# A change to a kernel

A Trainium2 kernel in Tile. Each change is traced through the code before it is run; then its result is given, and at the end why.

## The reference

~~~python
import math
import jax, jax.numpy as jnp
from jax import lax
import numpy as np
D_MODEL = 1024
BATCH = 1
SEQ = 1024
DEPTH = 1
D_CONV_BR = D_MODEL
CONV_A_WIDTH = 3
SSM_EXPAND = 2
D_SSM = SSM_EXPAND * D_MODEL
SSM_HEAD_DIM = 64
SSM_HEADS = D_SSM // SSM_HEAD_DIM
SSM_GROUPS = 4
HEADS_PER_GROUP = SSM_HEADS // SSM_GROUPS
SSM_STATE = 128
SSM_CONV_WIDTH = 4
SSM_CHUNK = 128
D_XBC = D_SSM + 2 * SSM_GROUPS * SSM_STATE
SPLIT_SIZES = (
    D_CONV_BR,
    D_CONV_BR,
    D_CONV_BR,
    D_CONV_BR,
    D_SSM,
    D_XBC,
    SSM_HEADS,
    D_MODEL,
    D_MODEL,
)
N_IN = sum(SPLIT_SIZES)
DEEPNORM_ALPHA = (2 * DEPTH) ** 0.25
DEEPNORM_BETA = (8 * DEPTH) ** -0.25
LN_EPS = 1e-5
RMS_EPS = 1e-5
DT_MIN = 1e-3
DT_MAX = 1e-1
A_INIT_MIN = 1.0
A_INIT_MAX = 16.0
kernel_name = "hybrid_shortconv_ssd_gated_merge_deepnorm"
def layer_norm(x, g, b):
    xf = x.astype(jnp.float32)
    mu = jnp.mean(xf, axis=-1, keepdims=True)
    var = jnp.mean(jnp.square(xf - mu), axis=-1, keepdims=True)
    return ((xf - mu) * lax.rsqrt(var + LN_EPS) * g + b).astype(x.dtype)
def causal_depthwise_conv(x, w):
    k = w.shape[0]
    return lax.conv_general_dilated(
        x, w[:, None, :].astype(x.dtype), window_strides=(1,), padding=[(k - 1, 0)],
        dimension_numbers=("NWC", "WIO", "NWC"), feature_group_count=x.shape[-1])
def gated_group_rmsnorm(y, z, g):
    h = (y * jax.nn.silu(z)).astype(jnp.float32)
    hg = h.reshape(*h.shape[:-1], SSM_GROUPS, -1)
    hg = hg * lax.rsqrt(jnp.mean(jnp.square(hg), axis=-1, keepdims=True) + RMS_EPS)
    return (hg.reshape(h.shape) * g).astype(y.dtype)
def ssd_chunked(x, dt, a, b_mat, c_mat):
    bsz, seq = x.shape[0], x.shape[1]
    q = SSM_CHUNK
    nc = seq // q
    g, r, p, n = SSM_GROUPS, HEADS_PER_GROUP, SSM_HEAD_DIM, SSM_STATE
    x = x.astype(jnp.float32)
    dt = dt.astype(jnp.float32)
    xd = (x * dt[..., None]).reshape(bsz, nc, q, g, r, p)
    a_cum = jnp.cumsum((dt * a).reshape(bsz, nc, q, g, r), axis=2)
    bc = b_mat.astype(jnp.float32).reshape(bsz, nc, q, g, n)
    cc = c_mat.astype(jnp.float32).reshape(bsz, nc, q, g, n)
    causal = jnp.tril(jnp.ones((q, q), dtype=bool))
    seg = a_cum[:, :, :, None] - a_cum[:, :, None, :]
    decay_in = jnp.exp(jnp.where(causal[:, :, None, None], seg, -jnp.inf))
    cb = jnp.einsum("bclgn,bcsgn->bclsg", cc, bc)
    y_diag = jnp.einsum("bclsgr,bcsgrp->bclgrp", cb[..., None] * decay_in, xd)
    decay_to_end = jnp.exp(a_cum[:, :, -1:] - a_cum)
    chunk_states = jnp.einsum("bcsgn,bcsgrp->bcgrpn", bc, xd * decay_to_end[..., None])
    chunk_decay = jnp.exp(a_cum[:, :, -1])
    def step(state, inp):
        dec, new = inp
        return state * dec[..., None, None] + new, state
    init = jnp.zeros((bsz, g, r, p, n), jnp.float32)
    _, prev = lax.scan(step, init, (jnp.moveaxis(chunk_decay, 1, 0), jnp.moveaxis(chunk_states, 1, 0)))
    prev = jnp.moveaxis(prev, 0, 1)
    y_off = jnp.einsum("bclgn,bcgrpn->bclgrp", cc, prev) * jnp.exp(a_cum)[..., None]
    return (y_diag + y_off).reshape(bsz, seq, SSM_HEADS * p)
def setup_inputs(seed: int = 0) -> dict:
    key = jax.random.key(seed)
    ks = jax.random.split(key, 20)
    f32 = jnp.float32
    nrm = lambda k, shape, s: jax.random.normal(k, shape, f32) * s
    x = jax.random.normal(ks[0], (BATCH, SEQ, D_MODEL), f32)
    ln_in_g = 1.0 + nrm(ks[1], (D_MODEL,), 0.02)
    ln_in_b = nrm(ks[2], (D_MODEL,), 0.02)
    w_in = nrm(ks[3], (DEPTH, D_MODEL, N_IN), D_MODEL ** -0.5)
    conv_a_w = nrm(ks[4], (DEPTH, CONV_A_WIDTH, D_CONV_BR), CONV_A_WIDTH ** -0.5)
    w_a_out = nrm(ks[5], (DEPTH, D_CONV_BR, D_MODEL), DEEPNORM_BETA * D_CONV_BR ** -0.5)
    conv_s_w = nrm(ks[6], (DEPTH, SSM_CONV_WIDTH, D_XBC), SSM_CONV_WIDTH ** -0.5)
    conv_s_b = nrm(ks[7], (DEPTH, D_XBC), 0.01)
    u = jax.random.uniform(ks[8], (DEPTH, SSM_HEADS), f32)
    dt0 = jnp.exp(u * (math.log(DT_MAX) - math.log(DT_MIN)) + math.log(DT_MIN))
    dt_bias = dt0 + jnp.log(-jnp.expm1(-dt0))
    a_log = jnp.log(jax.random.uniform(ks[9], (DEPTH, SSM_HEADS), f32, A_INIT_MIN, A_INIT_MAX))
    d_skip = 1.0 + nrm(ks[10], (DEPTH, SSM_HEADS), 0.1)
    norm_s_g = 1.0 + nrm(ks[11], (DEPTH, D_SSM), 0.02)
    w_s_out = nrm(ks[12], (DEPTH, D_SSM, D_MODEL), DEEPNORM_BETA * D_SSM ** -0.5)
    w_o = nrm(ks[13], (DEPTH, D_MODEL, D_MODEL), DEEPNORM_BETA * D_MODEL ** -0.5)
    ln_g = 1.0 + nrm(ks[14], (DEPTH, D_MODEL), 0.02)
    ln_b = nrm(ks[15], (DEPTH, D_MODEL), 0.02)
    return {"x": x, "ln_in_g": ln_in_g, "ln_in_b": ln_in_b, "w_in": w_in,
            "conv_a_w": conv_a_w, "w_a_out": w_a_out, "conv_s_w": conv_s_w, "conv_s_b": conv_s_b,
            "dt_bias": dt_bias, "a_log": a_log, "d_skip": d_skip, "norm_s_g": norm_s_g,
            "w_s_out": w_s_out, "w_o": w_o, "ln_g": ln_g, "ln_b": ln_b}
def reference(x, ln_in_g, ln_in_b, w_in, conv_a_w, w_a_out, conv_s_w, conv_s_b,
              dt_bias, a_log, d_skip, norm_s_g, w_s_out, w_o, ln_g, ln_b):
    bsz, seq = x.shape[0], x.shape[1]
    offsets = np.cumsum(SPLIT_SIZES)[:-1].tolist()
    bc_split = [D_SSM, D_SSM + SSM_GROUPS * SSM_STATE]
    h = layer_norm(x, ln_in_g, ln_in_b)
    for i in range(DEPTH):
        proj = h @ w_in[i]
        u, b_gate, c_gate, z_a, z_s, xbc, dt_raw, g_a, g_s = jnp.split(proj, offsets, axis=-1)
        y_a = jax.nn.silu(z_a) * b_gate * causal_depthwise_conv(c_gate * u, conv_a_w[i])
        y_a = y_a @ w_a_out[i]
        xbc = jax.nn.silu(causal_depthwise_conv(xbc, conv_s_w[i]) + conv_s_b[i])
        xs, bs, cs = jnp.split(xbc, bc_split, axis=-1)
        dt = jax.nn.softplus(dt_raw.astype(jnp.float32) + dt_bias[i].astype(jnp.float32))
        a = -jnp.exp(a_log[i].astype(jnp.float32))
        xs_h = xs.reshape(bsz, seq, SSM_HEADS, SSM_HEAD_DIM)
        y_s = ssd_chunked(xs_h, dt, a,
                          bs.reshape(bsz, seq, SSM_GROUPS, SSM_STATE),
                          cs.reshape(bsz, seq, SSM_GROUPS, SSM_STATE))
        y_s = y_s + (xs_h.astype(jnp.float32) * d_skip[i].astype(jnp.float32)[:, None]).reshape(bsz, seq, D_SSM)
        y_s = gated_group_rmsnorm(y_s.astype(h.dtype), z_s, norm_s_g[i]) @ w_s_out[i]
        mixed = jax.nn.sigmoid(g_a) * y_a + jax.nn.sigmoid(g_s) * y_s
        out = mixed @ w_o[i]
        h = layer_norm(DEEPNORM_ALPHA * h + out, ln_g[i], ln_b[i])
    return h
_drawn_inputs = setup_inputs
def setup_inputs(seed=0):
    import zlib
    import numpy as np
    out = dict(_drawn_inputs(seed))
    spreads = {}
    factors = {'conv_s_b': 8.0, 'd_skip': 4.519, 'norm_s_g': 8.0, 'ln_g': 2.878, 'ln_b': 2.865}
    for name, (base, spread) in spreads.items():
        noise = np.random.default_rng([zlib.crc32(name.encode()), seed]).standard_normal(out[name].shape)
        drawn = base * np.exp(spread * noise) if base else spread * noise
        out[name] = __import__('jax').numpy.asarray(drawn.astype(out[name].dtype))
    for name, factor in factors.items():
        out[name] = (out[name] * factor).astype(out[name].dtype)
    return out
~~~

## The kernel

This version passes the check below. Parts that the changes do not touch are left out, as marked.

~~~python
from contextlib import ExitStack
import concourse.bass as bass
import concourse.tile as tile
from concourse import mybir
from concourse._compat import with_exitstack
F32 = mybir.dt.float32
F32R = mybir.dt.float32r
AF = mybir.ActivationFunctionType
ALU = mybir.AluOpType
PSUM = bass.MemoryType.PSUM
P = 128
L = 1024
D = 1024
KT = D // P
HALF = 512
NCH = 8
H = 32
G = 4
HD = 64
HG = 4
ALPHA = 2.0 ** 0.25
EPS = 1e-5
T_U, T_B, T_C, T_ZA, T_ZS, T_X, T_BM, T_CM, T_GA, T_GS = 0, 8, 16, 24, 32, 48, 64, 68, 72, 80
C_CW, C_CB, C_CA, C_LG, C_LB, C_NG, C_D = 0, 96, 120, 144, 152, 160, 176
@with_exitstack
def trunk_kernel(ctx: ExitStack, tc: tile.TileContext, x, w_in, w_dt, w_a, w_s, w_o, par, con,
                 dt_bias, a_log, ln_in_g, ln_in_b, ln_g, ln_b, out):
    nc = tc.nc
    V, S, Gp, PE, SP = nc.vector, nc.scalar, nc.gpsimd, nc.tensor, nc.sync
    def dram(name, n):
        return [tc.dram_tile([P, L], F32, name=f"{name}{j}") for j in range(n)]
    yag_d, sgs_d, sga_d, ya_d, res_d = (dram(n, KT) for n in ("yag_d", "sgs_d", "sga_d", "ya_d", "res_d"))
    xg_d, gat_d, zs_d = ([tc.dram_tile([P, 4, L], F32, name=f"{n}{g}") for g in range(G)] for n in ("xg_d", "gat_d", "zs_d"))
    bc_d = [tc.dram_tile([P, 2, L], F32, name=f"bc_d{g}") for g in range(G)]
    cum_d = tc.dram_tile([H, L], F32, name="cum_d")
    ecum_d = tc.dram_tile([H, L], F32, name="ecum_d")
    ssq_d = [tc.dram_tile([1, L], F32, name=f"ssq_d{g}") for g in range(G)]
    rst_d = [tc.dram_tile([1, L], F32, name=f"rst_d{g}") for g in range(G)]
    cst = ctx.enter_context(tc.tile_pool(name="cst", bufs=1))
    con_t = cst.tile([P, 512], F32, name="con_t")
    ident, upper, slow, ones = (con_t[:, i * P:(i + 1) * P] for i in range(4))
    par_t = cst.tile([P, 192], F32, name="par_t")
    def pc(col):
        return par_t[:, col:col + 1]
    eps_t = cst.tile([P, 1], F32, name="eps_t")
    V.memset(eps_t, EPS)
    mv_t = cst.tile([P, NCH, 2], F32, name="mv_t")
    rs_t = cst.tile([P, NCH], F32, name="rs_t")
    nb_t = cst.tile([P, NCH], F32, name="nb_t")
    dt_t = cst.tile([P, H, NCH], F32, name="dt_t")
    cum_t = cst.tile([P, H, NCH], F32, name="cum_t")
    dte_t = cst.tile([P, H, NCH], F32, name="dte_t")
    cdec_t = cst.tile([P, H, NCH], F32, name="cdec_t")
    def rsqrt(pool, r, v, n, tag):
        ve = pool.tile([P, n], F32, tag=tag + "a", name=tag + "a")
        q = pool.tile([P, n], F32, tag=tag + "b", name=tag + "b")
        S.activation(q, v, AF.Sqrt, bias=eps_t, scale=1.0)
        V.tensor_scalar(ve, v, EPS, -0.5, ALU.add, ALU.mult)
        V.reciprocal(r, q)
        if n == 1:
            V.scalar_tensor_tensor(q, r, ve, r, ALU.mult, ALU.mult)
        else:
            V.tensor_tensor(q, r, r, ALU.mult)
            V.tensor_tensor(q, q, ve, ALU.mult)
        V.scalar_tensor_tensor(r, q, 1.5, r, ALU.add, ALU.mult)
    def finish_stats(pool, st, mv, rs, nb, tag):
        V.bn_aggr(mv, st)
        rsqrt(pool, rs, mv[:, 1:2], 1, tag)
        V.scalar_tensor_tensor(nb, mv[:, 0:1], -1.0, rs, ALU.mult, ALU.mult)
    def sub_split(lo, full, hi, eng):
        return eng.tensor_tensor(lo, full, hi.bitcast(F32), ALU.subtract)
    def flat(t):
        return t.rearrange("p k f -> p (k f)")
    hp = tc.alloc_tile_pool(name="hp", bufs=1, side="right", reuse_waits="tile")
    ap = ctx.enter_context(tc.tile_pool(name="A", bufs=1, reuse_waits="tile"))
    pa = ctx.enter_context(tc.tile_pool(name="PA", bufs=1, space=PSUM, reuse_waits="tile"))
    est = tc.alloc_tile_pool(name="E", bufs=1, reuse_waits="tile")
    def unit(i, name):
        return hp.tile([P, 2, HALF], F32R, tag=f"q{i}", name=name)
    def full_unit(i, name):
        return hp.tile([P, L], F32, tag=f"q{i}", name=name)
    def otile(name):
        return ap.tile([P, L], F32, tag="O", name=name, bufs=4)
    def cv(name):
        return ap.tile([P, L], F32, tag="cv", name=name, bufs=2)
    def rawt(name):
        return ap.tile([P, HALF], F32, tag="raw", name=name, bufs=8)
    def bank(tag, name):
        return pa.tile([P, HALF], F32, tag=tag, name=name, bufs={"U": 2, "yy": 2}.get(tag, 1))
    B = {}
    PLACE = {"t2": 0, "t1": 1, "t3": 2, "t4": 3}
    def b_unit(n, k):
        i = 4 * k + PLACE[n] if n in PLACE else 16 + 4 * ("b11", "b21", "b22").index(n) + k
        B[n, k] = unit(i, f"{n}_{k}")
        return B[n, k]
    POST = [16 + k for k in range(4)] + [20 + k for k in range(4)]
    POST += [4 * k + PLACE[n] for n in ("t2", "t1", "t3", "t4") for k in range(4)] + [24 + k for k in range(4)]
    n_post = [0]
    def post_unit(name):
        n_post[0] += 1
        return unit(POST[(n_post[0] - 1) % 28], name)
    PROD = {1: ("a11", "b11"), 2: ("a12", "b21"), 3: ("s4", "b22"), 4: ("a22", "t4"),
            5: ("s1", "t1"), 6: ("s2", "t2"), 7: ("s3", "t3")}
    def xp(i):
        return ("cv", T_X + 2 * i, T_X + 2 * i + 1)
    def zp(i):
        return ("zs", T_ZS + 2 * i, T_ZS + 2 * i + 1)
# ... lines 108 to 110 left out
    EARLY = 3
# ... lines 112 to 118 left out
    NP = len(pairs)
    assert NP == 44
    items = [("p", p, j) for p in range(EARLY) for j in (1, 2)]
# ... lines 122 to 126 left out
    items.append(late)
    items += [("a", j, kh) for j in range(KT) for kh in range(2)]
    items += [("s", g, j) for g in range(G) for j in range(KT)]
    LA, LF = 3, 5
    raws, s1s, ops = {}, {}, {}
    def fetch(n):
        if n >= len(items) or items[n][:2] in raws or items[n] in raws:
            return
        kind, i, j = items[n]
        if kind == "p":
            blocks = {}
            for w in ("a11", "a12", "a21", "a22"):
                k0 = (int(w[2]) - 1) * HALF
                r = est.tile([P, HALF], F32, name=f"e{i}_{w}") if i < 2 else rawt(f"raw{i}_{w}")
                SP.dma_start(r, w_in[pairs[i][int(w[1])], :, k0:k0 + HALF])
                blocks[w] = r
            raws[kind, i] = blocks
        else:
            r = rawt(f"raw_{kind}{i}_{j}")
            SP.dma_start(r, w_a[i, :, j * HALF:(j + 1) * HALF] if kind == "a" else
                         w_s[4 * i + j // 2, :, j % 2 * HALF:(j % 2 + 1) * HALF])
            raws[items[n]] = r
    def combine(p):
        if p in s1s:
            return
        r = raws["p", p]
        s1 = est.tile([P, HALF], F32, name=f"es1_{p}") if p < 2 else ap.tile([P, HALF], F32, tag="s1", name=f"s1_{p}")
        Gp.tensor_tensor(s1, r["a21"], r["a22"], ALU.add)
        Gp.tensor_tensor(r["a21"], r["a11"], r["a21"], ALU.subtract)
        Gp.tensor_tensor(r["a11"], s1, r["a11"], ALU.subtract)
        Gp.tensor_tensor(r["a12"], r["a12"], r["a11"], ALU.subtract)
        s1s[p] = {"s1": s1, "s3": r["a21"], "s2": r["a11"], "s4": r["a12"]}
    def prep(n, eng=None):
        if n >= len(items) or n in ops:
            return None
        fetch(n)
        kind, i, j = items[n]
        if kind == "p":
            which = PROD[j][0]
            if which[0] == "s":
                combine(i)
                src = s1s[i][which]
            else:
                src = raws["p", i][which]
        else:
            src = raws[items[n]]
        hi = ap.tile([P, 4, P], F32R, tag="whi", name=f"whi{kind}{i}_{j}", bufs=LA + 1)
        if eng is None:
            S.activation(flat(hi), src, AF.Copy)
        else:
            eng.tensor_copy(flat(hi), src)
        lo = ap.tile([P, 4, P], F32R, tag="wlo", name=f"wlo{kind}{i}_{j}", bufs=LA + 1)
        ops[n] = hi, lo
        return sub_split(flat(lo), src, flat(hi), V)
    xs = []
    for s in range(NCH):
        xt = full_unit(s, f"x{s}")
        SP.dma_start(xt, x[s * P:(s + 1) * P, :])
        xs.append(xt)
        if s == 3:
            SP.dma_start(con_t, con)
            SP.dma_start(par_t, par)
            wdt_raw = rawt("wdt_raw")[:, :KT * H].rearrange("p (k h) -> p k h", k=KT)
            SP.dma_start(wdt_raw, w_dt)
            fetch(0)
    db_t, al_t = (cdec_t.rearrange("p h c -> p (h c)")[:, i * H:(i + 1) * H] for i in range(2))
    SP.dma_start(db_t, dt_bias.partition_broadcast(P))
    SP.dma_start(al_t, a_log.partition_broadcast(P))
    wdt = est.tile([P, KT, 2 * H], F32R, name="wdt")
    warm = rawt("warm")
# ... lines 197 to 199 left out
    for i in range(7):
        PE.matmul(wps, lhsT=warm[:, :P], rhs=warm, start=True, stop=True)
    last = {}
    def q(eng, f):
        if eng in last:
            with tc.issue_after(last[eng].ins):
                ins = f()
        else:
            ins = f()
        last[eng] = ins
        return ins
    lst = {}
    def stats(s, i):
        if i == 0:
            lst[s] = cst.tile([P, 2, 6], F32, tag="lst", name=f"lst{s}", bufs=2)
        q(V, lambda: V.bn_stats(lst[s][:, i, :], xs[s][:, i * HALF:(i + 1) * HALF]))
        if i == 1:
            q(V, lambda: V.bn_aggr(mv_t[:, s, :], lst[s]))
    def factors(s, between=lambda: None):
        ss = slice(s, s + 2)
        ve, r0 = (cst.tile([P, 2], F32, tag=f"ln{i}", name=f"ln{i}_{s}") for i in range(2))
# ... lines 221 to 228 left out
        q(V, lambda: V.scalar_tensor_tensor(nb_t[:, ss], mv_t[:, ss, 0], -1.0, r, ALU.mult, ALU.mult))
    def norm(s, eng):
        xt, r, nb = xs[s], rs_t[:, s:s + 1], nb_t[:, s:s + 1]
        if eng is V:
            q(V, lambda: V.tensor_scalar(xt, xt, r, nb, ALU.mult, ALU.add))
        else:
            q(S, lambda: S.activation(xt, xt, AF.Identity, bias=nb, scale=r))
    hf = [{}, {}]
    def evac(hf_i, k, ps):
        if k % 4 not in hf[hf_i]:
            hf[hf_i][k % 4] = full_unit(8 + 2 * (k % 4) + hf_i, f"hf{hf_i}{k % 4}")
        full = hf[hf_i][k % 4][:, k // 4 * HALF:(k // 4 + 1) * HALF]
        q(S, lambda: S.activation(full, ps, AF.Identity, bias=pc(C_LB + k), scale=pc(C_LG + k)))
        name = {(0, 0): "b11", (0, 1): "b21", (1, 1): "b22"}.get((hf_i, k // 4))
        if name:
            u = b_unit(name, k % 4)
            q(V, lambda: V.tensor_copy(u[:, 0, :], full))
            q(V, lambda: sub_split(u[:, 1, :], full, u[:, 0, :], V))
# ... lines 247 to 281 left out
    def second_half():
        order = (0, 4, 1, 5, 2, 6, 3, 7)
        trs = {k: bank(("c4", "tr", "st")[i % 3], f"tr1{k}") for i, k in enumerate(order)}
        for k in order:
            for s in (4, 5, 7, 6):
                PE.transpose(trs[k][:, s % 4 * P:(s % 4 + 1) * P], xs[s][:, k * P:(k + 1) * P], ident)
            evac(1, k, trs[k])
# ... lines 289 to 302 left out
    def dt_project(hf_i):
        dps = bank("c4", f"dps{hf_i}")
        steps = [(k, "b11") for k in range(4)] + ([(k, "t1") for k in range(4)] if hf_i else [])
        steps += [(k, "b22" if hf_i else "b21") for k in range(4, KT)]
        for i, (k, n) in enumerate(steps):
            u = B[n, k % 4]
            PE.matmul(dps[:2 * H, :], lhsT=wdt[:, k, :], rhs=u[:, 0, :], start=(i == 0), stop=False)
            PE.matmul(dps[:2 * H, :], lhsT=wdt[:, k, :], rhs=u[:, 1, :], start=False, stop=(i == len(steps) - 1))
        S.activation(dT[hf_i][:2 * H, :], dps[:2 * H, :], AF.Copy)
    w4 = []
    def dt_turn():
        trd = bank("tr", "trd")
        trd3 = trd.rearrange("p (c h) -> p c h", c=NCH)
        for c in range(NCH):
            PE.transpose(trd3[:, c, :], dT[c // 4][:2 * H, c % 4 * P:(c % 4 + 1) * P], ident[:2 * H, :2 * H])
        w4.append(cv("w4").rearrange("p (i h c) -> p i h c", i=4, h=H))
        v = w4[0][:, 0]
        S.activation(v, trd3[:, :, 0:H].rearrange("p c h -> p h c"), AF.Copy)
        V.tensor_tensor(v, v, trd3[:, :, H:].rearrange("p c h -> p h c"), ALU.add)
        V.tensor_tensor(v, v, db_t.unsqueeze(2).to_broadcast([P, H, NCH]), ALU.add)
    def dt_values():
        v, e, s1, s2 = (w4[0][:, i] for i in range(4))
        S.activation(e, v, AF.Abs)
        ex = S.activation(e, e, AF.Exp, bias=0.0, scale=-1.0)
        V.tensor_scalar(s1, e, 2.0, None, ALU.add)
        V.reciprocal(s2, s1)
        V.tensor_tensor(s1, e, s2, ALU.mult)
        V.tensor_tensor(s2, s1, s1, ALU.mult)
        V.tensor_scalar(e, s2, 2.0 / 17.0, 2.0 / 15.0, ALU.mult, ALU.add)
        for d in (13, 11, 9, 7, 5, 3, 1):
            V.tensor_tensor(e, e, s2, ALU.mult)
            V.tensor_scalar(e, e, 2.0 / d, None, ALU.add)
        V.tensor_tensor(e, e, s1, ALU.mult)
        V.tensor_scalar(v, v, 0.0, None, ALU.max)
        V.tensor_tensor(dt_t, v, e, ALU.add)
        with tc.issue_after(ex.ins):
            S.activation(al_t, al_t, AF.Exp)
        V.scalar_tensor_tensor(s1, dt_t, -1.0, al_t.unsqueeze(2).to_broadcast([P, H, NCH]), ALU.mult, ALU.mult)
        s1f = s1.rearrange("p h c -> p (h c)")
        pc1 = bank("tr", "pc1")
        PE.matmul(pc1[:, 0:256], lhsT=upper, rhs=s1f, start=True, stop=True)
        PE.matmul(pc1[:, 256:512], lhsT=slow, rhs=s1f, start=True, stop=True)
        cumf = cum_t.rearrange("p h c -> p (h c)")
        V.tensor_copy(cumf, pc1[:, 0:256])
        S.activation(dte_t.rearrange("p h c -> p (h c)"), pc1[:, 256:512], AF.Exp)
        pc2 = bank("st", "pc2")
        PE.matmul(pc2[:, 0:256], lhsT=ones, rhs=s1f, start=True, stop=True)
        S.activation(cdec_t.rearrange("p h c -> p (h c)"), pc2[:, 0:256], AF.Exp)
        for i in range(2):
            PE.transpose(pc2[:, 256 + i * P:256 + (i + 1) * P], cumf[:, i * P:(i + 1) * P], ident)
        ce = cv("ceT")
        cT, eT = (ce[:, i * 256:(i + 1) * 256].rearrange("p (i l) -> p i l", i=2) for i in range(2))
        V.tensor_copy(cT.rearrange("p i l -> p (i l)"), pc2[:, 256:512])
        S.activation(eT.rearrange("p i l -> p (i l)"), pc2[:, 256:512], AF.Exp)
        for i in range(2):
            rows = slice(i * 16, (i + 1) * 16)
            SP.dma_start(cum_d[rows, :].rearrange("h (c l) -> (h c) l", c=NCH), cT[:, i, :])
            SP.dma_start(ecum_d[rows, :].rearrange("h (c l) -> (h c) l", c=NCH), eT[:, i, :])
    kept, taken = {}, set()
    def take(p, o1, o2):
        kind, ta, tb = pairs[p]
        if kind == "uc":
            i = ta - T_U
            V.tensor_tensor(o1, o2, o1, ALU.mult)
            acc = cv(f"acc{i}")
            S.activation(acc, o1, AF.Copy, scale=pc(C_CA + 3 * i + 2))
            for d in (1, 2):
                V.scalar_tensor_tensor(acc[:, d:], o1[:, :L - d], pc(C_CA + 3 * i + 2 - d), acc[:, d:], ALU.mult, ALU.add)
            kept[i] = acc
        elif kind == "bz":
            i = ta - T_B
            acc = kept.pop(i)
            V.tensor_tensor(o1, o1, acc, ALU.mult)
            S.activation(o2, o2, AF.Silu)
            V.tensor_tensor(o2, o2, o1, ALU.mult)
            SP.dma_start(ya_d[i], o2)
        elif kind == "cv":
            for t, r in ((ta, o1), (tb, o2)):
                j = t - T_X
                o = cv(f"cv{t}")
                S.activation(o, r, AF.Identity, bias=pc(C_CB + j), scale=pc(C_CW + 4 * j + 3))
                for d in (1, 2, 3):
                    V.scalar_tensor_tensor(o[:, d:], r[:, :L - d], pc(C_CW + 4 * j + 3 - d), o[:, d:], ALU.mult, ALU.add)
                S.activation(o, o, AF.Silu)
                dst = xg_d[j // 4][:, j % 4, :] if j < 16 else bc_d[(j - 16) % 4][:, (j - 16) // 4, :]
                S.dma_start(dst, o)
        else:
            for t, r in ((ta, o1), (tb, o2)):
                S.activation(r, r, AF.Silu if kind == "zs" else AF.Sigmoid)
                dst = {"zs": lambda: zs_d[(t - T_ZS) // 4][:, (t - T_ZS) % 4, :], "ga": lambda: sga_d[t - T_GA],
                       "gs": lambda: sgs_d[t - T_GS]}[kind]()
                S.dma_start(dst, r)
        taken.add(p)
    sd = {}
    XT, ZS, BC, EM, YT, XD, XW, CB, BS, ST = ({} for _ in range(10))
    def srows(g, c):
        return slice(c * P, (c + 1) * P)
    def s_load(n):
        g, c = divmod(n, NCH)
        cs = srows(g, c)
        for i in range(2):
            EM[n, i] = sd["p"].tile([P, HG, P], F32, tag="em", name=f"em{n}_{i}", bufs=4)
            h0 = 8 * g + 4 * i
            SP.dma_start(EM[n, i], cum_d[h0:h0 + HG, cs].partition_broadcast(P))
        BC[n] = sd["p"].tile([P, 2, P], F32, tag="bc", name=f"bc{n}", bufs=2)
        SP.dma_start(BC[n], bc_d[g][:, :, cs])
    def s_load_x(n):
        g, c = divmod(n, NCH)
        XT[n] = sd["p"].tile([P, 4, P], F32, tag="x", name=f"xT{n}", bufs=2)
        SP.dma_start(XT[n], xg_d[g][:, :, srows(g, c)])
    def s_load_y(n):
        g, c = divmod(n, NCH)
        YT[n] = sd["p"].tile([P, 4, P], F32, tag="y", name=f"y{n}", bufs=2)
        if c > 0:
            for i in range(2):
                src = ecum_d[8 * g:8 * g + 8, srows(g, c)].rearrange("(t i) l -> i t l", i=2)[i]
                SP.dma_start(YT[n][i * HD:(i + 1) * HD], src.partition_broadcast(HD))
    def s_load_z(n):
        g, c = divmod(n, NCH)
        ZS[n] = sd["p"].tile([P, 4, P], F32, tag="z", name=f"z{n}", bufs=2)
        SP.dma_start(ZS[n], zs_d[g][:, :, srows(g, c)])
    def s_decay(n, i):
        g, c = divmod(n, NCH)
        em = EM[n, i]
        for h in range(HG):
            S.activation(em[:, h, :], em[:, h, :], AF.Relu, bias=cum_t[:, 8 * g + 4 * i + h, c:c + 1], scale=-1.0)
        for j in range(2 if i else 0):
            S.activation(EM[n, j], EM[n, j], AF.Exp, bias=0.0, scale=-1.0)
    def s_turn(n, i):
        g, c = divmod(n, NCH)
        ps = bank("tr", f"tr{n}_{i}")
        for t in range(2):
            PE.transpose(ps[:, t * P:(t + 1) * P], XT[n][:, 2 * i + t, :], ident)
        hs = slice(8 * g + 4 * i, 8 * g + 4 * i + HG)
        if i == 0:
            if c < NCH - 1:
                PE.transpose(ps[:, 256:384], BC[n][:, 0, :], ident)
                BS[n] = sd["p"].tile([P, P], F32, tag="bs", name=f"bs{n}", bufs=2)
                S.activation(BS[n], ps[:, 256:384], AF.Copy)
            PE.matmul(ps[:, 384:512], lhsT=BC[n][:, 0, :], rhs=BC[n][:, 1, :], start=True, stop=True)
            CB[n] = sd["p"].tile([P, P], F32, tag="cb", name=f"cb{n}", bufs=1)
            V.tensor_tensor(CB[n], ps[:, 384:512], upper, ALU.mult)
        xd = sd["p"].tile([P, HG, HD], F32, tag="xd", name=f"xd{n}_{i}", bufs=2)
        V.tensor_tensor(xd, ps[:, 0:256].rearrange("p (h d) -> p h d", h=HG),
                        dt_t[:, hs, c].unsqueeze(2).to_broadcast([P, HG, HD]), ALU.mult)
        XD[n, i] = xd
    def s_mask(n):
        for i in range(2):
            V.tensor_tensor(EM[n, i], EM[n, i], CB[n].unsqueeze(1).to_broadcast([P, HG, P]), ALU.mult)
    def s_weigh(n):
        g, c = divmod(n, NCH)
        for i in range(2 if c < NCH - 1 else 0):
            hs = slice(8 * g + 4 * i, 8 * g + 4 * i + HG)
            xw = XW[n, i] = sd["p"].tile([P, HG, HD], F32, tag="xw", name=f"xw{n}_{i}", bufs=2)
            Gp.tensor_tensor(xw, XD[n, i], dte_t[:, hs, c].unsqueeze(2).to_broadcast([P, HG, HD]), ALU.mult)
    YA, YB = {}, {}
    def s_main(n):
        g, c = divmod(n, NCH)
        YA[n] = bank("yy", f"ya{n}")
        if c > 0:
            YB[n] = bank("yy", f"yb{n}")
            for t in range(4):
                PE.matmul(YB[n][:, t * P:(t + 1) * P], lhsT=ST[g][:, t * P:(t + 1) * P], rhs=BC[n][:, 1, :],
                          start=True, stop=True)
        for i in range(2):
            for h in range(HG):
                t, o = 2 * i + h // 2, (h % 2) * HD
                PE.matmul(YA[n][o:o + HD, t * P:(t + 1) * P], lhsT=XD[n, i][:, h, :], rhs=EM[n, i][:, h, :],
                          start=True, stop=True)
        if c < NCH - 1:
            st = bank("st", f"st{n}")
            for i in range(2):
                PE.matmul(st[:, i * 256:(i + 1) * 256], lhsT=BS[n], rhs=XW[n, i].rearrange("p h d -> p (h d)"),
                          start=True, stop=True)
            if c == 0:
                ST[g] = sd["p"].tile([P, HALF], F32, tag="S", name=f"S{g}", bufs=1)
                S.activation(ST[g], st, AF.Copy)
            else:
                s3 = ST[g].rearrange("p (h d) -> p h d", h=8)
                Gp.tensor_tensor(s3, s3, cdec_t[:, 8 * g:8 * g + 8, c].unsqueeze(2).to_broadcast([P, 8, HD]), ALU.mult)
                V.tensor_tensor(ST[g], st, ST[g], ALU.add)
    def s_rows(n):
        g, c = divmod(n, NCH)
        y = YT[n].rearrange("p t l -> p (t l)")
        if c > 0:
            V.tensor_tensor(y, YB[n], y, ALU.mult)
            V.tensor_tensor(y, YA[n], y, ALU.add)
        else:
            S.activation(y, YA[n], AF.Copy)
    def s_gate(n):
        g, c = divmod(n, NCH)
        y = YT[n]
        for t in range(4):
            V.scalar_tensor_tensor(y[:, t, :], XT[n][:, t, :], pc(C_D + 4 * g + t), y[:, t, :], ALU.mult, ALU.add)
        V.tensor_tensor(y, y, ZS[n], ALU.mult)
        z = ZS[n]
        S.activation(z, y, AF.Square)
        Gp.tensor_tensor(z[:, 0:2, :], z[:, 0:2, :], z[:, 2:4, :], ALU.add)
        Gp.tensor_tensor(z[:, 0, :], z[:, 0, :], z[:, 1, :], ALU.add)
    def s_store(n):
        g, c = divmod(n, NCH)
        SP.dma_start(gat_d[g][:, :, srows(g, c)], YT[n])
    def s_sum(n):
        g, c = divmod(n, NCH)
        ps = bank("tr", f"trs{n}")
        PE.matmul(ps[0:1, 256:384], lhsT=ones[:, 0:1], rhs=ZS[n][:, 0, :], start=True, stop=True)
        row = sd["p"].tile([1, P], F32, tag="row", name=f"row{n}", bufs=1)
        S.activation(row, ps[0:1, 256:384], AF.Copy, scale=1.0 / 512.0)
        S.dma_start(ssq_d[g][:, srows(g, c)], row)
        if c == NCH - 1:
            group_rstd(g)
    def group_rstd(g):
        ms = cst.tile([P, NCH], F32, tag="ms", name=f"ms{g}")
        Gp.dma_start(ms, ssq_d[g].squeeze(0).rearrange("(p c) -> p c", c=NCH))
        r = cst.tile([P, NCH], F32, tag="rr", name=f"rr{g}")
        rsqrt(cst, r, ms, NCH, "rq")
        Gp.dma_start(rst_d[g].squeeze(0).rearrange("(p c) -> p c", c=NCH), r)
    NS = G * NCH
    micro = []
    def stage(*fs):
        fs = [f for f in fs if f[1] < NS]
        if fs:
            micro.append((max(f[1] for f in fs) // NCH, fs))
    stage((s_load, 0), (s_load_x, 0))
    stage((s_load, 1), (s_load_x, 1), (s_load_y, 0), (s_load_z, 0))
    stage((s_decay, 0, 0))
    stage((s_decay, 0, 1))
    stage((s_turn, 0, 0))
    stage((s_turn, 0, 1))
    stage((s_mask, 0), (s_weigh, 0))
    for n in range(NS):
        stage((s_main, n), (s_decay, n + 1, 0))
        stage((s_rows, n), (s_decay, n + 1, 1), (s_load, n + 2))
        stage((s_gate, n))
        stage((s_turn, n + 1, 0), (s_load_y, n + 1))
        stage((s_turn, n + 1, 1), (s_store, n), (s_load_x, n + 2))
        stage((s_mask, n + 1))
        stage((s_sum, n), (s_weigh, n + 1), (s_load_z, n + 1))
    def start_post():
        sd["p"].release()
        xp_ = sd["x"] = tc.alloc_tile_pool(name="X", bufs=1, reuse_waits="tile")
        for k in range(KT):
            r = xtile(k % 7, f"ya{k}")
            SP.dma_start(r, ya_d[k])
            ya_raw[k] = r
    def xtile(i, name, dt=F32, shape=(P, L)):
        return sd["x"].tile(list(shape), dt, tag=f"x{i}", name=name)
    ya_raw, Y, acc, sga, M, WO = {}, {}, {}, {}, {}, {}
    def halves(s, k, src):
        for hf_i in range(2):
            u = Y[s, k, hf_i] = post_unit(f"{s}_{k}{hf_i}")
            part = src[:, hf_i * HALF:(hf_i + 1) * HALF]
            S.activation(u[:, 0, :], part, AF.Copy)
            sub_split(u[:, 1, :], part, u[:, 0, :], V)
    def prep_y(g, k):
        rb = otile(f"rb{g}_{k}")
        Gp.dma_start(rb, rst_d[g].squeeze(0).partition_broadcast(P))
        y = otile(f"gt{4 * g + k}")
        Gp.dma_start(y, gat_d[g][:, k, :])
        V.scalar_tensor_tensor(y, y, pc(C_NG + 4 * g + k), rb, ALU.mult, ALU.mult)
        halves(f"y{g}", k, y)
    n_bank = [0]
    def pbank(name):
        n_bank[0] += 1
        return bank(("U", "cx", "yy", "tr", "U", "c4", "yy", "st")[n_bank[0] % 8], name)
    def mm3(ps, hi, lo, k, u, start, stop):
        PE.matmul(ps, lhsT=hi[:, k, :], rhs=u[:, 0, :], start=start, stop=False)
        PE.matmul(ps, lhsT=hi[:, k, :], rhs=u[:, 1, :], start=False, stop=False)
        PE.matmul(ps, lhsT=lo[:, k, :], rhs=u[:, 0, :], start=False, stop=stop)
    hcols = (slice(0, HALF), slice(HALF, L))
    abank = {}
    def item_a(j, kh, hi, lo):
        if kh == 0:
            sga[j] = otile(f"sga{j}")
            SP.dma_start(sga[j], sga_d[j])
        for hf_i in range(2):
            if kh == 0:
                abank[hf_i] = pbank(f"p_wa{j}_{hf_i}")
            for k in range(4):
                mm3(abank[hf_i], hi, lo, k, Y["a", 4 * kh + k, hf_i], kh == 0 and k == 0, kh == 1 and k == 3)
        if kh == 1:
            for hf_i in range(2):
                V.tensor_tensor(sga[j][:, hcols[hf_i]], abank[hf_i], sga[j][:, hcols[hf_i]], ALU.mult)
            SP.dma_start(yag_d[j], sga[j])
            if 1 <= j < 5:
                prep_y(0, j - 1)
    gy = {}
    def load_gy(j):
        for n, src in (("sg", sgs_d), ("yg", yag_d)):
            gy[n, j] = otile(f"{n}{j}")
            SP.dma_start(gy[n, j], src[j])
    def split_wo(k, hf_i, u):
        r = rawt(f"raw_wo{k}_{hf_i}")
        SP.dma_start(r, w_o[k, :, hcols[hf_i]])
        WO[k, hf_i] = u
        S.activation(u[:, 0, :], r, AF.Copy)
        sub_split(u[:, 1, :], r, u[:, 0, :], V)
    norm_t = {}
    def residual(s):
# ... lines 602 to 608 left out
        S.activation(r, r, AF.Identity, bias=nb_t[:, s:s + 1], scale=rs_t[:, s:s + 1])
        Gp.tensor_tensor(r, r, norm_t["ag"], ALU.mult)
        Gp.tensor_tensor(r, r, norm_t["ab"], ALU.add)
        Gp.dma_start(res_d[s], r)
    def item_s(g, j, hi, lo):
        if g == 0:
            acc[j] = xtile(j, f"acc{j}") if j < 7 else cv("acc7")
        ps = [pbank(f"p_ws{g}_{j}_{i}") for i in range(2)]
        for hf_i in range(2):
            for k in range(4):
                mm3(ps[hf_i], hi, lo, k, Y[f"y{g}", k, hf_i], k == 0, k == 3)
        if g < 3 and 1 <= j < 5:
            prep_y(g + 1, j - 1)
        if g == 1:
            residual(j)
        if g == 3 and j < KT - 1:
            load_gy(j + 1)
        for hf_i in range(2):
            sl = hcols[hf_i]
            part = acc[j][:, sl]
            if g == 0:
                S.activation(part, ps[hf_i], AF.Copy)
                continue
            V.tensor_tensor(part, ps[hf_i], part, ALU.add)
            if g == 3:
                V.tensor_tensor(part, part, gy["sg", j][:, sl], ALU.mult)
                V.tensor_tensor(part, part, gy["yg", j][:, sl], ALU.add)
                u = M[j, hf_i] = post_unit(f"m{j}_{hf_i}")
                S.activation(u[:, 0, :], part, AF.Copy)
                sub_split(u[:, 1, :], part, u[:, 0, :], V)
        if g == 2 and j == KT - 1:
            load_gy(0)
        if g == 3:
            if j < 4:
                split_wo(j, 0, unit(POST[8 + j], f"wo{j}_0"))
            if 1 <= j < 5:
                split_wo(3 + j, 0, xtile(j - 1, f"wo{3 + j}_0", F32R, (P, 2, HALF)))
            if j == 5:
                for n, i, src in (("lg", 4, ln_g), ("lb", 5, ln_b)):
                    norm_t[n] = xtile(i, n)
                    SP.dma_start(norm_t[n], src.partition_broadcast(P))
    U, C4, O = {}, {}, {}
    EBANK = {(0, 1): "U", (1, 1): "yy", (2, 1): "yy", (0, 2): "cx", (1, 2): "U", (2, 2): "cx",
             (0, 3): "c4", (1, 3): "tr", (2, 3): "st", (0, 5): "cx", (1, 5): "tr", (2, 5): "st",
             (0, 4): "cx", (1, 4): "tr", (2, 4): "st"}
    def item_p(p, j, hi, lo):
        early = p < EARLY
        if j == 1:
            U[p] = bank(EBANK[p, 1] if early else "U", f"pU{p}")
            O[p] = otile(f"oa{p}") if p != 2 else est.tile([P, L], F32, name="oa2"), \
                otile(f"ob{p}") if p != 2 else est.tile([P, L], F32, name="ob2")
# ... lines 660 to 663 left out
        elif j in (5, 3):
# ... lines 665 to 678 left out
        if j == 1:
            S.activation(oal, ps, AF.Copy)
        elif j == 2:
            V.tensor_tensor(oal, ps, oal, ALU.add)
        elif j == 4:
            V.tensor_tensor(obl, ps, obl, ALU.add)
            if early:
                take(p, *O.pop(p))
        elif early:
            if j == 3:
                S.activation(oah, ps, AF.Copy)
            elif j == 6:
                V.tensor_tensor(oah, ps, oah, ALU.add)
            elif j == 5:
                V.tensor_tensor(oah, ps, oah, ALU.add)
                S.activation(obh, ps, AF.Copy)
            else:
                V.tensor_tensor(obh, ps, obh, ALU.add)
                S.activation(obl, ps, AF.Copy)
        elif j == 6:
            S.activation(oah, ps, AF.Copy)
        elif j == 7:
            S.activation(obl, ps, AF.Copy)
            V.tensor_tensor(obh, C4[p], obl, ALU.add)
        elif j == 3:
            V.tensor_tensor(oah, ps, oah, ALU.add)
            take(p, *O.pop(p))
    for n, (kind, i, j) in enumerate(items):
        for m in range(n, n + LF + 1):
            fetch(m)
        for m in range(n, n + LA + 1):
            prep(m)
        hi, lo = ops.pop(n)
        ops[n] = None
        if kind == "p":
            item_p(i, j, hi, lo)
            if n == 2 * EARLY - 1:
                dt_project(0)
                second_half()
            if n == 3 * EARLY - 1:
                quarter_sums()
            if n == 4 * EARLY + 1:
                dt_project(1)
                dt_turn()
            if n == 7 * EARLY - 2:
                dt_values()
            if n == 7 * EARLY - 1:
                est.release()
                sd["p"] = tc.alloc_tile_pool(name="S", bufs=1, reuse_waits="tile")
            elif n >= 7 * EARLY and micro:
                if group_at[micro[0][0]] in taken:
                    for f, *a in micro.pop(0)[1]:
                        f(*a)
                if not micro:
                    start_post()
            if i == NP - 1 and j in (2, 6, 5, 7):
                assert not micro
                for k in range(2):
                    kk = 2 * (2, 6, 5, 7).index(j) + k
                    halves("a", kk, ya_raw[kk])
        elif kind == "a":
            item_a(i, j, hi, lo)
        else:
            item_s(i, j, hi, lo)
    for k in range(KT):
        split_wo(k, 1, unit(POST[12 + k], f"wo{k}_1"))
    lg, lb = norm_t["lg"], norm_t["lb"]
    res, st = {}, {}
    def load_res(s):
        res[s] = otile(f"res{s}")
        SP.dma_start(res[s], res_d[s])
    def project(s, i, lo, n):
        sl = slice(lo, lo + n)
        ps = pbank(f"p_wo{s}_{i}")[:, :n]
        for k in range(KT):
            mh, ml = (M[k, s // 4][:, v, s % 4 * P:(s % 4 + 1) * P] for v in range(2))
            w = WO[k, lo // HALF]
            cols = slice(lo % HALF, lo % HALF + n)
            PE.matmul(ps, lhsT=mh, rhs=w[:, 0, cols], start=(k == 0), stop=False)
            PE.matmul(ps, lhsT=mh, rhs=w[:, 1, cols], start=False, stop=False)
            PE.matmul(ps, lhsT=ml, rhs=w[:, 0, cols], start=False, stop=(k == KT - 1))
        V.tensor_tensor(res[s][:, sl], ps, res[s][:, sl], ALU.add)
        V.bn_stats(st[s][:, i, :], res[s][:, sl])
    def norm_out(s, n):
        last_row = s == NCH - 1
        r = res[s]
        mv = cst.tile([P, 2], F32, tag="mv", name=f"mv{s}", bufs=2)
        rs, nb = (cst.tile([P, 1], F32, tag="w" + n_, name=f"{n_}{s}", bufs=2) for n_ in ("rs", "nb"))
# ... lines 767 to 779 left out
    for s in range(NCH):
        if s != 1:
            st[s] = cst.tile([P, 3, 6], F32, tag="st", name=f"st{s}", bufs=2)
        if s == 0:
            st[1] = cst.tile([P, 3, 6], F32, tag="st", name="st1", bufs=2)
# ... lines 785 to 803 left out
    def tiles(m):
        k, n = m.shape
        return m.reshape(k // P, P, n // P, P).transpose(2, 1, 0, 3).reshape(n // P, P, k)
    def cols(m):
        return m.reshape(-1, P).T
# ... lines 809 to 831 left out
def kernel(**inputs):
# ... lines 833 to 839 left out
    for name, a in _layout(inputs).items():
        a = _np.ascontiguousarray(a)
        arrays[f"in_{name}_dram"] = a
        args.append(nc.dram_tensor(f"in_{name}_dram", a.shape, _mybir.dt.from_np(a.dtype), kind="ExternalInput").ap())
    args.append(nc.dram_tensor("out_0_dram", (L, D), F32, kind="ExternalOutput").ap())
# ... lines 845 to 849 left out
~~~

## The check

Each version is built for the chip and then run in the instruction-level simulator with its race detector on. The run must end, and the outputs must be finite and agree with the reference within bounds. A version can fail by a data race, a semaphore race, a deadlock, NaN or inf, wrong values, a read of memory that it has not written, or a refusal by the build. The simulator fills memory that was never written with NaN and refuses most reads of bytes that still belong to an earlier tile. Tile gives a tile its slot at its first write; tiles of one tag take their slots in the order in which the code first writes them, while other ready work may be reordered; a deadlock over slots is found when the kernel is built.

## Change 1, to the kernel above

~~~diff
--- before.py
+++ after.py
@@ -26,7 +26,17 @@
 def trunk_kernel(ctx: ExitStack, tc: tile.TileContext, x, w_in, w_dt, w_a, w_s, w_o, par, con,
                  dt_bias, a_log, ln_in_g, ln_in_b, ln_g, ln_b, out):
     nc = tc.nc
-    V, S, Gp, PE, SP = nc.vector, nc.scalar, nc.gpsimd, nc.tensor, nc.sync
+    pinned = [False]
+    class Queue:
+        def __init__(self, engine):
+            self.engine = engine
+        def __getattr__(self, name):
+            f = getattr(self.engine, name)
+            def issue(*a, **k):
+                ins = f(*a, **k)
+                return tc.keep_in_program_order(ins) if pinned[0] else ins
+            return issue
+    V, S, Gp, PE, SP = (Queue(e) for e in (nc.vector, nc.scalar, nc.gpsimd, nc.tensor, nc.sync))
     def dram(name, n):
         return [tc.dram_tile([P, L], F32, name=f"{name}{j}") for j in range(n)]
     yag_d, sgs_d, sga_d, ya_d, res_d = (dram(n, KT) for n in ("yag_d", "sgs_d", "sga_d", "ya_d", "res_d"))
@@ -150,34 +160,55 @@
         if p in s1s:
             return
         r = raws["p", p]
-        s1 = est.tile([P, HALF], F32, name=f"es1_{p}") if p < 2 else ap.tile([P, HALF], F32, tag="s1", name=f"s1_{p}")
+        s1, s2 = (est.tile([P, HALF], F32, name=f"e{n}_{p}") if p < 2 and n == "s1" else
+                  r["a11"] if p < 2 else ap.tile([P, HALF], F32, tag=n, name=f"{n}_{p}") for n in ("s1", "s2"))
         Gp.tensor_tensor(s1, r["a21"], r["a22"], ALU.add)
-        Gp.tensor_tensor(r["a21"], r["a11"], r["a21"], ALU.subtract)
-        Gp.tensor_tensor(r["a11"], s1, r["a11"], ALU.subtract)
-        Gp.tensor_tensor(r["a12"], r["a12"], r["a11"], ALU.subtract)
-        s1s[p] = {"s1": s1, "s3": r["a21"], "s2": r["a11"], "s4": r["a12"]}
-    def prep(n, eng=None):
+        if p < 2:
+            Gp.tensor_tensor(r["a21"], r["a11"], r["a21"], ALU.subtract)
+            Gp.tensor_tensor(s2, s1, r["a11"], ALU.subtract)
+        else:
+            Gp.tensor_tensor(s2, s1, r["a11"], ALU.subtract)
+            Gp.tensor_tensor(r["a21"], r["a11"], r["a21"], ALU.subtract)
+        s1s[p] = {"s1": s1, "s3": r["a21"], "s2": s2}
+    def combine_last(p):
+        if "s4" in s1s[p]:
+            return
+        a12 = raws["p", p]["a12"]
+        Gp.tensor_tensor(a12, a12, s1s[p]["s2"], ALU.subtract)
+        s1s[p]["s4"] = a12
+    def source(n):
+        kind, i, j = items[n]
+        if kind != "p":
+            return raws[items[n]]
+        which = PROD[j][0]
+        if which[0] == "s":
+            combine(i)
+            if which == "s4":
+                combine_last(i)
+            return s1s[i][which]
+        return raws["p", i][which]
+    his = {}
+    def prep_hi(n, eng=None):
+        if n >= len(items) or n in his:
+            return
+        fetch(n)
+        src = source(n)
+        kind, i, j = items[n]
+        hi = his[n] = ap.tile([P, 4, P], F32R, tag="whi", name=f"whi{kind}{i}_{j}", bufs=LA + 1)
+        if eng is None:
+            S.activation(flat(hi), src, AF.Copy)
+        else:
+            eng.tensor_copy(flat(hi), src)
+    def prep_lo(n):
         if n >= len(items) or n in ops:
             return None
-        fetch(n)
         kind, i, j = items[n]
-        if kind == "p":
-            which = PROD[j][0]
-            if which[0] == "s":
-                combine(i)
-                src = s1s[i][which]
-            else:
-                src = raws["p", i][which]
-        else:
-            src = raws[items[n]]
-        hi = ap.tile([P, 4, P], F32R, tag="whi", name=f"whi{kind}{i}_{j}", bufs=LA + 1)
-        if eng is None:
-            S.activation(flat(hi), src, AF.Copy)
-        else:
-            eng.tensor_copy(flat(hi), src)
-        lo = ap.tile([P, 4, P], F32R, tag="wlo", name=f"wlo{kind}{i}_{j}", bufs=LA + 1)
-        ops[n] = hi, lo
-        return sub_split(flat(lo), src, flat(hi), V)
+        lo = ap.tile([P, 4, P], F32R, tag="wlo", name=f"wlo{kind}{i}_{j}", bufs=LA)
+        ops[n] = his[n], lo
+        return sub_split(flat(lo), source(n), flat(his[n]), V)
+    def prep(n, eng=None):
+        prep_hi(n, eng)
+        return prep_lo(n)
     xs = []
     for s in range(NCH):
         xt = full_unit(s, f"x{s}")
@@ -363,36 +394,47 @@
         kind, ta, tb = pairs[p]
         if kind == "uc":
             i = ta - T_U
-            V.tensor_tensor(o1, o2, o1, ALU.mult)
-            acc = cv(f"acc{i}")
-            S.activation(acc, o1, AF.Copy, scale=pc(C_CA + 3 * i + 2))
-            for d in (1, 2):
-                V.scalar_tensor_tensor(acc[:, d:], o1[:, :L - d], pc(C_CA + 3 * i + 2 - d), acc[:, d:], ALU.mult, ALU.add)
-            kept[i] = acc
+            def scale():
+                kept[i] = cv(f"acc{i}")
+                S.activation(kept[i], o1, AF.Copy, scale=pc(C_CA + 3 * i + 2))
+            def conv():
+                acc = kept[i]
+                for d in (1, 2):
+                    V.scalar_tensor_tensor(acc[:, d:], o1[:, :L - d], pc(C_CA + 3 * i + 2 - d), acc[:, d:], ALU.mult, ALU.add)
+            steps = [lambda: V.tensor_tensor(o1, o2, o1, ALU.mult), scale, conv]
         elif kind == "bz":
             i = ta - T_B
-            acc = kept.pop(i)
-            V.tensor_tensor(o1, o1, acc, ALU.mult)
-            S.activation(o2, o2, AF.Silu)
-            V.tensor_tensor(o2, o2, o1, ALU.mult)
-            SP.dma_start(ya_d[i], o2)
+            def first():
+                V.tensor_tensor(o1, o1, kept.pop(i), ALU.mult)
+                S.activation(o2, o2, AF.Silu)
+            steps = [first, lambda: V.tensor_tensor(o2, o2, o1, ALU.mult), lambda: SP.dma_start(ya_d[i], o2)]
         elif kind == "cv":
-            for t, r in ((ta, o1), (tb, o2)):
+            o = {}
+            def conv(t, r):
                 j = t - T_X
-                o = cv(f"cv{t}")
-                S.activation(o, r, AF.Identity, bias=pc(C_CB + j), scale=pc(C_CW + 4 * j + 3))
+                o[t] = cv(f"cv{t}")
+                S.activation(o[t], r, AF.Identity, bias=pc(C_CB + j), scale=pc(C_CW + 4 * j + 3))
                 for d in (1, 2, 3):
-                    V.scalar_tensor_tensor(o[:, d:], r[:, :L - d], pc(C_CW + 4 * j + 3 - d), o[:, d:], ALU.mult, ALU.add)
-                S.activation(o, o, AF.Silu)
-                dst = xg_d[j // 4][:, j % 4, :] if j < 16 else bc_d[(j - 16) % 4][:, (j - 16) // 4, :]
-                S.dma_start(dst, o)
-        else:
-            for t, r in ((ta, o1), (tb, o2)):
+                    V.scalar_tensor_tensor(o[t][:, d:], r[:, :L - d], pc(C_CW + 4 * j + 3 - d), o[t][:, d:], ALU.mult, ALU.add)
+            def close(t):
+                j = t - T_X
+                S.activation(o[t], o[t], AF.Silu)
+                S.dma_start(xg_d[j // 4][:, j % 4, :] if j < 16 else bc_d[(j - 16) % 4][:, (j - 16) // 4, :], o[t])
+            steps = [lambda: conv(ta, o1), lambda: conv(tb, o2), lambda: close(ta), lambda: close(tb)]
+        else:
+            def gate(t, r):
                 S.activation(r, r, AF.Silu if kind == "zs" else AF.Sigmoid)
-                dst = {"zs": lambda: zs_d[(t - T_ZS) // 4][:, (t - T_ZS) % 4, :], "ga": lambda: sga_d[t - T_GA],
-                       "gs": lambda: sgs_d[t - T_GS]}[kind]()
-                S.dma_start(dst, r)
-        taken.add(p)
+                S.dma_start({"zs": lambda: zs_d[(t - T_ZS) // 4][:, (t - T_ZS) % 4, :], "ga": lambda: sga_d[t - T_GA],
+                             "gs": lambda: sgs_d[t - T_GS]}[kind](), r)
+            steps = [lambda: gate(ta, o1), lambda: gate(tb, o2)]
+        steps[-1] = (lambda f: lambda: (f(), taken.add(p)))(steps[-1])
+        if p < EARLY:
+            for f in steps:
+                f()
+        else:
+            for i, f in enumerate(steps):
+                later.setdefault(now[0] + i, []).append(f)
+    later, now = {}, [0]
     sd = {}
     XT, ZS, BC, EM, YT, XD, XW, CB, BS, ST = ({} for _ in range(10))
     def srows(g, c):
@@ -419,7 +461,7 @@
                 SP.dma_start(YT[n][i * HD:(i + 1) * HD], src.partition_broadcast(HD))
     def s_load_z(n):
         g, c = divmod(n, NCH)
-        ZS[n] = sd["p"].tile([P, 4, P], F32, tag="z", name=f"z{n}", bufs=2)
+        ZS[n] = sd["p"].tile([P, 4, P], F32, tag="z", name=f"z{n}", bufs=1)
         SP.dma_start(ZS[n], zs_d[g][:, :, srows(g, c)])
     def s_decay(n, i):
         g, c = divmod(n, NCH)
@@ -455,7 +497,7 @@
             hs = slice(8 * g + 4 * i, 8 * g + 4 * i + HG)
             xw = XW[n, i] = sd["p"].tile([P, HG, HD], F32, tag="xw", name=f"xw{n}_{i}", bufs=2)
             Gp.tensor_tensor(xw, XD[n, i], dte_t[:, hs, c].unsqueeze(2).to_broadcast([P, HG, HD]), ALU.mult)
-    YA, YB = {}, {}
+    YA, YB, NS_ = {}, {}, {}
     def s_main(n):
         g, c = divmod(n, NCH)
         YA[n] = bank("yy", f"ya{n}")
@@ -480,7 +522,11 @@
             else:
                 s3 = ST[g].rearrange("p (h d) -> p h d", h=8)
                 Gp.tensor_tensor(s3, s3, cdec_t[:, 8 * g:8 * g + 8, c].unsqueeze(2).to_broadcast([P, 8, HD]), ALU.mult)
-                V.tensor_tensor(ST[g], st, ST[g], ALU.add)
+                NS_[n] = st
+    def s_state(n):
+        if n in NS_:
+            g = n // NCH
+            V.tensor_tensor(ST[g], NS_[n], ST[g], ALU.add)
     def s_rows(n):
         g, c = divmod(n, NCH)
         y = YT[n].rearrange("p t l -> p (t l)")
@@ -495,8 +541,10 @@
         for t in range(4):
             V.scalar_tensor_tensor(y[:, t, :], XT[n][:, t, :], pc(C_D + 4 * g + t), y[:, t, :], ALU.mult, ALU.add)
         V.tensor_tensor(y, y, ZS[n], ALU.mult)
+    def s_square(n):
+        S.activation(ZS[n], YT[n], AF.Square)
+    def s_fold(n):
         z = ZS[n]
-        S.activation(z, y, AF.Square)
         Gp.tensor_tensor(z[:, 0:2, :], z[:, 0:2, :], z[:, 2:4, :], ALU.add)
         Gp.tensor_tensor(z[:, 0, :], z[:, 0, :], z[:, 1, :], ALU.add)
     def s_store(n):
@@ -533,11 +581,11 @@
     for n in range(NS):
         stage((s_main, n), (s_decay, n + 1, 0))
         stage((s_rows, n), (s_decay, n + 1, 1), (s_load, n + 2))
-        stage((s_gate, n))
-        stage((s_turn, n + 1, 0), (s_load_y, n + 1))
-        stage((s_turn, n + 1, 1), (s_store, n), (s_load_x, n + 2))
-        stage((s_mask, n + 1))
-        stage((s_sum, n), (s_weigh, n + 1), (s_load_z, n + 1))
+        stage((s_gate, n), (s_state, n))
+        stage((s_turn, n + 1, 0), (s_square, n), (s_load_y, n + 1))
+        stage((s_turn, n + 1, 1), (s_fold, n), (s_store, n), (s_load_x, n + 2))
+        stage((s_mask, n + 1), (s_weigh, n + 1))
+        stage((s_sum, n), (s_load_z, n + 1))
     def start_post():
         sd["p"].release()
         xp_ = sd["x"] = tc.alloc_tile_pool(name="X", bufs=1, reuse_waits="tile")
@@ -703,11 +751,28 @@
         elif j == 3:
             V.tensor_tensor(oah, ps, oah, ALU.add)
             take(p, *O.pop(p))
+    first_of = {}
+    for n, it in enumerate(items):
+        if it[0] == "p" and it[2] == 1:
+            first_of[n] = it[1]
+    START = 7 * EARLY
     for n, (kind, i, j) in enumerate(items):
-        for m in range(n, n + LF + 1):
-            fetch(m)
-        for m in range(n, n + LA + 1):
-            prep(m)
+        now[0] = n
+        pinned[0] = kind == "p" and n >= START
+        for k in range(n, n + LF + 1):
+            fetch(k)
+        if n >= START and n + 2 in first_of:
+            combine(first_of[n + 2])
+        if n >= START and n - 2 in first_of:
+            combine_last(first_of[n - 2])
+        if n < START or kind != "p":
+            for k in range(n, n + LA + 1):
+                prep_hi(k)
+                if k < n + LA:
+                    prep_lo(k)
+        else:
+            prep_hi(n + LA)
+            prep_lo(n + LA - 1)
         hi, lo = ops.pop(n)
         ops[n] = None
         if kind == "p":
@@ -720,12 +785,19 @@
             if n == 4 * EARLY + 1:
                 dt_project(1)
                 dt_turn()
-            if n == 7 * EARLY - 2:
+            if n == START - 2:
                 dt_values()
-            if n == 7 * EARLY - 1:
+            if n == START - 1:
                 est.release()
                 sd["p"] = tc.alloc_tile_pool(name="S", bufs=1, reuse_waits="tile")
-            elif n >= 7 * EARLY and micro:
+        elif kind == "a":
+            item_a(i, j, hi, lo)
+        else:
+            item_s(i, j, hi, lo)
+        for f in later.pop(n, ()):
+            f()
+        if kind == "p" and n >= START:
+            if micro:
                 if group_at[micro[0][0]] in taken:
                     for f, *a in micro.pop(0)[1]:
                         f(*a)
@@ -736,10 +808,6 @@
                 for k in range(2):
                     kk = 2 * (2, 6, 5, 7).index(j) + k
                     halves("a", kk, ya_raw[kk])
-        elif kind == "a":
-            item_a(i, j, hi, lo)
-        else:
-            item_s(i, j, hi, lo)
     for k in range(KT):
         split_wo(k, 1, unit(POST[12 + k], f"wo{k}_1"))
     lg, lb = norm_t["lg"], norm_t["lb"]
~~~

### Trace

1. Hunks in order.
- `Queue` wraps every engine; with `pinned[0]` set, each instruction goes through `tc.keep_in_program_order`.
- `combine`: new pool-A tag "s2" ([128,512] fp32, bufs 1) for p≥2; s4 moves to `combine_last`; `prep` splits into `prep_hi`/`prep_lo`; "wlo" bufs go from 4 to 3.
- `take`: cut into steps, deferred through `later[now+i]` for p≥3; tags "cv" (2) and "O" (4), DRAM ya_d, xg_d, bc_d, zs_d.
- "z" bufs go from 2 to 1.
- `s_state`, `s_square`, `s_fold` are split off; PSUM "st", ST, ZS.
- The stage list is reordered.
- Main loop: early `combine`, `combine_last`, new prep distances, the `later` drain, then micro stages and `halves`.

2. Is a11 or a12 overwritten before its own product is split? Late pairs start at START=21; item_p's branches imply an order with j=1 first, j=2 second and `take` at j=3 last (the items list is partly left out). Let pair p have j=1 at n0.
- `prep_hi(n0)` runs at trip n0−3 and `prep_lo(n0)` at n0−2. For p≥2, a11 is no longer written, since s2 has its own tile.
- `combine(p)` at n0−2 writes a21, which no product reads raw.
- j=2 at n0+1 or n0+2: `prep_lo`, two trips before it, reads a12. `combine_last` writes a12 at n0+2, at least two trips later.
- Pair 3 (n0=21): the test `n + 2 in first_of` fails at n=19<START, so `combine(3)` comes from `source` when the first s-product is prepared. At n=23 `combine_last(3)` needs `s1s[3]`. `prep_hi(24)` ran at trip 21, and items 23 and 24 cannot both be the single a22 product, so the entry exists.
- Early pairs: items 0..5 are (0,1),(0,2),(1,1),(1,2),(2,1),(2,2). `prep_lo(0)` and `prep_lo(1)` run at trip 0. The first s-product is item 6 or later, prepared at trip 3 or later. `prep_lo(5)` runs at trip 3 with k=5, before `prep_hi(6)`. Raw reads precede the in-place writes.
- For p<2 the order a21=a11−a21, then a11=s1−a11, keeps s3 correct.

3. Handover at START. Trip 20 does hi up to 23 and lo up to 22. Trip 21 does `prep_hi(24)` and `prep_lo(23)`, so `ops[21]` exists. At the first "a" item the loop form resumes, with guards `n in his` and `n in ops`. Every `ops.pop(n)` finds its key.

4. Slots for whi, wlo, s1, s2, raw.
- whi (4): hi(n+3) takes the slot of hi(n−1), whose matmuls were traced in trip n−1.
- wlo (3): lo(n+2) takes the slot of lo(n−1), which is equally done.
- s1 and s2 (1 each): `combine(p)` at n0−2 needs the previous pair's readers traced. Its s1 and s2 products are split before trip n0−3, and `combine_last(p−1)` is at n0−4 or earlier. All readers come earlier.
- Tag "s2" is first used by pair 2. Pair 3's s2 is written at trip 19 or later, after `prep_lo(20)` at trip 18.
- raw (8): for p≥4, pair p is fetched at n0−5, after the last split of pair p−2 at n0−8 or earlier, so at most pair p−1's four tiles still hold slots.
No wait points forward here.

5. Deferred `take`: do the "O" slots hold? `take` runs at t=n0+7 or n0+8, with steps at t, t+1, t+2 and, for "cv", t+3. The next pair writes the other two O slots from t−1. Pair p+2 reuses these slots at t+6, after the last read at t+2.

6. "cv" slots (2) under pinning.
- uc at t: acc is written at t+1 and convolved at t+2. bz pops `kept` at t+7 at the earliest; the key is set.
- cv pair at t: o[ta] at t, o[tb] at t+1, closes at t+2 and t+3. The next user first writes at t+7.
- The order of cv allocations is unchanged. An acc live across a cv pair would now block, because both o tiles stay live until the closes, where before one slot could be cycled. The pairs list is left out. w4 and ceT are finished by n=19.
- The closures bind `o1`, `o2`, `i`. However, `for i, f in enumerate(steps)` runs in the same function scope as `i = ta - T_U`, and `scale`, `conv`, `first` and the bz store read `i` when they are called.

7. Following that rebinding. For p≥3 the steps run after the loop has ended, so `i` equals len(steps)−1.
- uc has 3 steps, so i=2 for every deferred uc pair: `kept[2] = cv("acc2")`, scaled with `pc(C_CA + 8)`, convolved with columns C_CA+7 and C_CA+6.
- bz has 3 steps, so i=2: `kept.pop(2)` succeeds, because the matching uc also stored under 2. No KeyError arises while uc and bz alternate, which two cv slots require.
- If an early uc pair (true i, run at once) were matched by a late bz, `kept.pop(2)` could raise at trace time. With EARLY=3 this depends on the pairs list, which is left out.
- The store becomes `SP.dma_start(ya_d[2], o2)` for every deferred bz pair.
- cv and gate steps use `t` and `j`, not `i`, and are unaffected.

8. Who writes ya_d[k]? There are 8 uc and 8 bz pairs among 44, and at most 3 pairs are early. A bz needs its uc first, so among three early pairs at most one is a bz. At least seven bz pairs are deferred and all write ya_d[2]. At least six of the eight ya_d tiles therefore get no writer. `start_post` runs `SP.dma_start(r, ya_d[k])` for k=0..7 and reads those unwritten DRAM tiles; `halves("a", kk, ya_raw[kk])` then copies and subtracts them. The repeated writes to ya_d[2] are plain write-after-write on one tracked tile and are seven items apart. The unwritten read occurs on every schedule.

9. SSD stages.
- "z" (1): `s_load_z(n+1)` follows `s_sum(n)`, the last reader of ZS[n], within the same stage.
- `s_state(n)` adds `st` two stages after s_main(n), after the GpSimd decay and before s_main(n+1) reads ST or rewrites the "st" bank. With c=0 and c=7 there is no entry.
- `s_square` comes after `s_gate`, then `s_fold`, then `s_sum`.
- y (2): `s_load_y(n+1)` takes the slot of y(n−1), already stored.
- xw(n+1) follows s_main(n), its slot's reader.
- `taken.add` moves to the last step, so micro loads still follow the DRAM stores, up to three items later. `assert not micro` depends on `group_at`, which is left out.

10. Space per partition: s2 +2 KiB, wlo −2 KiB, z −2 KiB. No growth.

11. Weighing. The slot and ordering checks close. The fault certain on the printed lines is the rebinding of `i`: most ya_d tiles are never written and are read in `start_post`. Wrong convolution weights occur earlier in time but show only at the final comparison. A trace-time KeyError or assert is possible but rests on omitted lines. The unwritten read is met first; the NaN fill it carries into the split and the matmuls follows from it. The forecast is a read of never-written memory.

Verdict before the run: it reads memory that it has not written, or goes out of bounds (chance of passing: 2 in 100).

### Result

The version produced NaN or inf.

~~~text
NonfiniteError: ya_d0_81 has 131072 nan elements, 100%
~~~

## Trying a fix

Steps 7 and 8 found this. `ya_d0` is `ya_d[0]`; 131072 = 128 × 1024, 100% of that tile, is NaN because the deferred store went to `ya_d[2]`. The repair must keep each pair's `i`, so the line `for i, f in enumerate(steps):` needs another loop name.

~~~diff
--- before.py
+++ after.py
@@ -433,6 +433,6 @@
                 f()
         else:
-            for i, f in enumerate(steps):
-                later.setdefault(now[0] + i, []).append(f)
+            for delay, f in enumerate(steps):
+                later.setdefault(now[0] + delay, []).append(f)
     later, now = {}, [0]
     sd = {}
~~~

Each call of `take` keeps its own `i`, so `scale`, `conv`, `first` and the store use the right columns and `ya_d` tile. Tile counts, space and issue order stay as in the version that already built, so a slot deadlock is unlikely. One risk is a bz store, now up to two items later, that `start_post` precedes; the pairs list is left out. Wrong values hidden by the NaN are the other. Both look small. Chance of passing: 88 in 100.

The patched version passed the check.

The pass confirms that the rebinding caused the failure, and the patch cures it: deferred steps again use their own pair's `i`, for the store target and the convolution columns alike. The patched version was not run on a chip. It gives up nothing of the change. The forecast's two risks, an early `start_post` and hidden wrong values, did not appear. The printed lines show no second place to mend.

## Why change 1 failed

A Python closure looks up a captured name when it is called, and a `for` loop binds its variable in the scope of the enclosing function; this is read from the code. Before the change `take` had no such loop and issued the store at once. A chip would be harmed too (not run): it would load whatever bytes that DRAM held as the input of the `w_a` matmuls.

The trace in hindsight. The trace reached the real cause; steps 6 to 8 decided it. Two side remarks are false. Step 7 says that two cv slots require uc and bz to alternate, but the order uc, uc, bz, bz fits two slots; it is the shared key 2 in `kept` that needs a uc before each bz. Step 8 puts the repeated writes to `ya_d[2]` seven items apart, but a deferred uc pair must lie between two deferred bz pairs to refill `kept[2]`, so at seven items a pair they are at least fourteen apart. Step 11 named both the unwritten read and the NaN fill, but the verdict named the wrong kind of failure: the message reports NaN, already on the DRAM tile itself.

The first result settles that neither `kept.pop(2)` raised nor `assert not micro` fired, since the program ran. It also shows that the bz pair with i = 0 was deferred. Steps 2, 6, 7 and 9 rested on the left-out `items`, `pairs` and `group_at`; the pass of the patched version bears out the slot and ordering checks for this program.

To carry over. When a change turns inline instruction code into closures that run later, check every name they capture for a rebinding that can come before the call, loop variables included. Then follow what such a name selects: here the DRAM tile that is written, the key in `kept` and the parameter columns.
